# Transformer layer with index-selected attention, differential attention and gated projections

A Trainium2 kernel in raw Bass, and a series of changes to it. Each change is traced through the code, then its result is given.

The kernel normalises 256 rows of width 2048, multiplies them by `w_in` in 27 column chunks of 8 units each, runs two attention branches on the results, and ends with gated and output projections plus a residual. Weights stream by DMA through a ring of 4 slots in `raw`; ScalarE writes the rounded F32R part into `hi`, VectorE writes the remainder into `lo`, and TensorE multiplies the parts so that precision close to fp32 is kept. PSUM banks 0 to 3 hold the chunk sums in two alternating pairs, banks from `T0` hold transposes, and banks from `S0` hold scores and weighted values. GpSimd builds `ident`, the causal blocks of `bias_b`, the rotary tables and the inverse square roots. Dependencies, also between two instructions of one engine, are ordered by counting semaphores such as `lo_ready`, `unit_done`, `chunk_out` and `pool_wrote`.

## The inputs

The reference program's inputs, by name, type and shape:

~~~text
x: float32 [1, 256, 2048]
positions: int32 [1, 256]
norm_gain: float32 [1, 2048]
w_in: float32 [1, 2048, 13392]
a_q_gain: float32 [1, 128]
a_k_gain: float32 [1, 128]
b_q_gain: float32 [1, 128]
b_k_gain: float32 [1, 128]
lambda_q1: float32 [1, 128]
lambda_k1: float32 [1, 128]
lambda_q2: float32 [1, 128]
lambda_k2: float32 [1, 128]
b_subln_gain: float32 [1, 256]
w_o_a: float32 [1, 1024, 2048]
w_o_b: float32 [1, 1024, 2048]
w_out: float32 [1, 2048, 2048]
~~~

## The kernel

This version passes the check below. Parts that the changes do not touch are left out, as marked.

~~~python
from contextlib import ExitStack
import concourse.bass as bass
from concourse import mybir
from concourse.alu_op_type import AluOpType as ALU
ACT = mybir.ActivationFunctionType
F32 = mybir.dt.float32
F32R = mybir.dt.float32r
I32 = mybir.dt.int32
P = 128
D = 2048
S = 256
RT = S // P
KT = D // P
HD = 128
IDX_HEADS, IDX_DIM = 16, 64
TOPK = S // 4
A_HEADS, B_HEADS = 8, 4
NORM_EPS, SUBLN_EPS = 1e-6, 1e-5
LAMBDA_INIT = 0.2
SCALE = HD ** -0.5
IDX_SCALE = IDX_HEADS ** -0.5 * IDX_DIM ** -0.5
CW = 512
X_CUTS = (0, 256, 512, 1024, 1536, 2048)
CK = 8
RING = 4
WARM_UP = (6, 2)
KIWI = IDX_DIM + IDX_HEADS
IDX_W = (384, 384, 256 + KIWI)
IDX_BLOCKS = tuple(w // P for w in IDX_W)
A_W = A_HEADS * HD
COL = {}
_at = 0
for _name, _width in (("qa", A_W), ("ka", A_W), ("va", A_W), ("ga", A_W), ("qi", A_W), ("kiwi", KIWI),
                      ("qb", A_W), ("kb", A_W), ("vb", A_W), ("gb", A_W), ("ma", D), ("mb", D)):
    COL[_name] = _at
    _at += _width
IN_COLS = _at
C_QK, C_V, C_G, C_M = 3, 11, 15, 19
C_O = 27
U_O = C_O * CK
U_W = U_O + 8 * 4
U_END = U_W + 4 * CK
C_INDEX = C_V + 1
U_TOPK = (C_INDEX + 4) * CK
U_A = U_TOPK + CK
U_B = U_A + 4 * A_HEADS
U_OGT = U_B + 8 * B_HEADS
assert U_OGT + 16 == U_O
NEG = -1.0e30
MARK = -3.0e38
# ... lines 51 to 53 left out
ROUND = 12582912.0
PI_BELOW = 3.1415925
HALF_PI = 1.5707963267948966
def chunk_width(c):
    return IDX_W[c] if c < C_QK else CW
def chunk_bank(c):
    return 2 * ((c + 1) % 2)
def build_layer(nc, x, positions, inv_freq, norm_gain, w_in, a_q_gain, a_k_gain, b_q_gain, b_k_gain,
# ... lines 62 to 64 left out
    with ExitStack() as ctx:
        place = [-(-nc.sbuf_base // 64) * 64]
        def sb(name, shape, dt=F32, at=None):
            size = 4
            for n in shape[1:]:
                size *= n
            offset = place[0] if at is None else at
            if at is None:
                place[0] += -(-size // 64) * 64
                assert place[0] <= nc.sbuf_usable_end, (name, place[0])
            return nc.alloc_sbuf_tensor_at(name, shape, dt, offset=offset)
        def sem(name):
            return ctx.enter_context(nc.semaphore(name))
        raw = sb("raw", [P, RING, 2, CW])
        hi = sb("hi", [P, RING, 2, CW], F32R)
        lo = sb("lo", [P, RING, 2, CW], F32R)
        hT_hi = sb("hT_hi", [P, KT, S], F32R)
        hT_lo = sb("hT_lo", [P, KT, S], F32R)
        qk_at = place[0]
        qkT = sb("qkT", [P, 5 * 8, S])
        ogT_hi = sb("ogT_hi", [P, KT, S], F32R, at=qk_at)
        ogT_lo = sb("ogT_lo", [P, KT, S], F32R, at=qk_at + 4 * KT * S)
        QI, QA, KA, QB, KB = 0, 8, 16, 24, 32
        v = sb("v", [P, RT, 2 * A_W])
        g = sb("g", [P, RT, 2 * A_W])
        m = sb("m", [P, RT, 2 * D])
        xr = m[:, 0, :].rearrange("p (r d) -> p r d", r=RT)
        ident = sb("ident", [P, P])
        stage = sb("stage", [P, RT, CW])
        roped = sb("roped", [P, RT, CW])
        swapped = sb("swapped", [P, RT, CW])
        QB_COLS = 3 * P
        work_flat = [stage[:, :, :].rearrange("p r n -> p (r n)"),
                     roped[:, :, :].rearrange("p r n -> p (r n)"),
                     swapped[:, :, :].rearrange("p r n -> p (r n)")]
        masked = [work_flat[0][:, i * QB_COLS:(i + 1) * QB_COLS] for i in range(2)]
        probs = [work_flat[1][:, i * QB_COLS:(i + 1) * QB_COLS] for i in range(2)]
        probsT = [work_flat[2][:, i * QB_COLS:(i + 1) * QB_COLS] for i in range(2)]
        rel = masked + probs
        score = sb("score", [P, QB_COLS])
        bias_a = sb("bias_a", [P, QB_COLS])
        bias_b = sb("bias_b", [P, QB_COLS])
        kiT = sb("kiT", [P, S])
        w_idx = sb("w_idx", [P, RT, IDX_HEADS])
        sub_gain = sb("sub_gain", [P, 2 * HD])
        gain_rows = sb("gain_rows", [KT, P])
        gainT = sb("gainT", [P, KT])
        top8 = sb("top8", [P, 2, 8])
        pos_i = sb("pos_i", [P, RT], I32)
        pos_f = sb("pos_f", [P, RT])
        half = sb("half", [P, 8])
        small = sb("small", [P, 96])
        ss_x, ms_x, rstd = small[:, 0:2], small[:, 2:4], small[:, 4:6]
        ss_h, ms_h, r_h = small[:, 8:16], small[:, 16:24], small[:, 24:32]
        lam_s, lam_e, neg_lam = small[:, 32:34], small[:, 34:36], small[:, 36:37]
        max_s, neg_max, sum_p = small[:, 40:44], small[:, 44:48], small[:, 48:52]
        inv_p, mix = small[:, 52:56], small[:, 56:58]
        ss_o, ms_o, r_o, f_o = small[:, 60:62], small[:, 62:64], small[:, 64:66], small[:, 66:68]
        v0 = v[:, 0, :]
        gains = v0[:, 0:512].rearrange("p (i d) -> p i d", i=4)
        lams = v0[:, 512:1024].rearrange("p (i d) -> p i d", i=4)
        lam_prod = v0[:, 1024:1280].rearrange("p (i d) -> p i d", i=2)
        v1 = v[:, 1, :]
        freq = v1[:, 0:64]
        def phases(n):
            return v1[:, 64 + 128 * n:192 + 128 * n]
        ang, turns, red1, red2, red3, red4, absr, sin_t, cos_t, nsin_t = (phases(n) for n in range(10))
        kst = v1[:, 1408:1568].rearrange("p (r n) -> p r n", r=RT)
        k_cos = v1[:, 1568:1696].rearrange("p (r n) -> p r n", r=RT)
        k_swap = v1[:, 1696:1824].rearrange("p (r n) -> p r n", r=RT)
        kr = v0[:, 1280:1536].rearrange("p (r n) -> p r n", r=RT)
        tab_c = g[:, 0, 0:1024].rearrange("p (i r d) -> p i r d", i=4, r=RT)
        tab_s = g[:, 0, 1024:2048].rearrange("p (i r d) -> p i r d", i=4, r=RT)
        tab_ci = g[:, 1, 0:128].rearrange("p (r d) -> p r d", r=RT)
        tab_si = g[:, 1, 128:256].rearrange("p (r d) -> p r d", r=RT)
        ps = ctx.enter_context(nc.psum_tensor("ps", [P, 8, CW], F32))
        T0, S0 = 4, 6
        x_landed = [sem(f"x_landed_{i}") for i in range(len(X_CUTS) - 1)]
        consts_landed = sem("consts_landed")
        gain_landed = sem("gain_landed")
        raw_landed = [sem(f"raw_landed_{i}") for i in range(RING)]
        res_landed = sem("res_landed")
        out_landed = sem("out_landed")
        ident_ready = sem("ident_ready")
        causal_ready = sem("causal_ready")
        pool_wrote = sem("pool_wrote")
        hi_ready, lo_ready, unit_done = sem("hi_ready"), sem("lo_ready"), sem("unit_done")
        chunk_out, tail_out = sem("chunk_out"), sem("tail_out")
        split_T, split_hi, split_lo = sem("split_T"), sem("split_hi"), sem("split_lo")
        gainT_psum, gainT_ready = sem("gainT_psum"), sem("gainT_ready")
        reduced, sin_ready = sem("reduced"), sem("sin_ready")
        index_tables_ready, tables_ready = sem("index_tables_ready"), sem("tables_ready")
        lam_sums, lam_exps = sem("lam_sums"), sem("lam_exps")
        x_squares, rstd_ready = sem("x_squares"), sem("rstd_ready")
        h_squares, r_h_ready, rope_done = sem("h_squares"), sem("r_h_ready"), sem("rope_done")
        qk_transposed, qkT_ready = sem("qk_transposed"), sem("qkT_ready")
        idx_scores, idx_relu, idx_added = sem("idx_scores"), sem("idx_relu"), sem("idx_added")
        scores, neg_max_ready, probs_ready = sem("scores"), sem("neg_max_ready"), sem("probs_ready")
        probsT_psum, probsT_ready, heads_psum, og_ready = (sem("probsT_psum"), sem("probsT_ready"),
                                                           sem("heads_psum"), sem("og_ready"))
        mixed = sem("mixed")
        o_squares, r_o_ready = sem("o_squares"), sem("r_o_ready")
        gates_ready = sem("gates_ready")
        merged = sem("merged")
        last_rows = sem("last_rows")
        dve_wrote = sem("dve_wrote")
        block = ctx.enter_context(nc.Block())
        @block.sync
        def _(sp):
            def load_x(j):
                at = slice(X_CUTS[j], X_CUTS[j + 1])
                sp.dma_start(xr[:, :, at], x_rows[:, :, at]).then_inc(x_landed[j], 16)
            def load(slot, u, weights, k0, col, width=CW):
                if not isinstance(u, int) or u >= RING:
                    sp.wait_ge(lo_ready, u - (RING - 1))
                src = weights[0][k0 * P:(k0 + 2) * P, bass.ds(col, width)].rearrange("(k p) n -> p k n", p=P)
                sp.dma_start(raw[:, slot, :, 0:width], src).then_inc(raw_landed[slot], 16)
            def load_chunk(c, col, width=CW):
                for i in range(CK):
                    load(i % RING, c * CK + i, w_in, 2 * i, col, width)
# ... lines 185 to 209 left out
            def load_projections(n):
                for b, weights in enumerate((w_o_a, w_o_b)):
                    for i in range(4):
                        load(i, n * 8 + (U_O + 4 * b + i), weights, 2 * i, n * CW)
# ... lines 214 to 221 left out
            for n in range(3):
                sp.wait_ge(tail_out, 8 + n + 1)
                sp.dma_start(out_rows[:, :, n * CW:(n + 1) * CW],
                             g[:, :, n * CW:(n + 1) * CW]).then_inc(out_landed, 16)
            for r in range(RT):
                sp.wait_ge(tail_out, 11 + r + 1)
                sp.dma_start(out_rows[:, r, 3 * CW:4 * CW], g[:, r, 3 * CW:4 * CW]).then_inc(out_landed, 16)
            sp.wait_ge(out_landed, 5 * 16)
        @block.gpsimd
        def _(pool):
            nc.gpsimd.memset(ident[:, :], 0.0).then_inc(pool_wrote, 1)
            nc.gpsimd.memset(bias_b[:, :], 0.0).then_inc(pool_wrote, 1)
            nc.gpsimd.memset(half[:, :], -0.5).then_inc(pool_wrote, 1)
            pool.wait_ge(pool_wrote, 3)
            nc.gpsimd.affine_select(out=ident[:, :], in_=ident[:, :], compare_op=ALU.not_equal, fill=1.0,
                                    base=0, pattern=[[-1, P]], channel_multiplier=1).then_inc(ident_ready, 1)
            for start in (0, 2 * P):
                blk = bias_b[:, start:start + P]
                last = nc.gpsimd.affine_select(out=blk, in_=blk, compare_op=ALU.is_ge, fill=NEG, base=0,
                                               pattern=[[-1, P]], channel_multiplier=1)
            last.then_inc(causal_ready, 1)
            wrote = [3]
            def mark(ins):
                ins.then_inc(pool_wrote, 1)
                wrote[0] = wrote[0] + 1
            def settle():
                pool.wait_ge(pool_wrote, wrote[0])
            tt, ts = nc.gpsimd.tensor_tensor, nc.gpsimd.tensor_scalar
            def root(out, mean, total, n, width, eps):
                mark(ts(mean, total, 1.0 / n, eps, ALU.mult, ALU.add))
                settle()
                return tt(out, mean, half[:, 0:width], ALU.pow)
            pool.wait_ge(consts_landed, 11 * 16)
            mark(nc.gpsimd.tensor_copy(pos_f[:, :], pos_i[:, :]))
            settle()
            for r in range(RT):
# ... lines 258 to 273 left out
            tt(absr, turns, red1, ALU.subtract).then_inc(reduced, 1)
            pool.wait_ge(x_squares, 1)
            root(rstd, ms_x, ss_x, D, RT, NORM_EPS).then_inc(rstd_ready, 1)
            pool.wait_ge(sin_ready, 2)
            mark(ts(nsin_t, sin_t, -1.0, None, ALU.mult))
            settle()
            rows = [[t[:, r * 64:(r + 1) * 64] for t in (cos_t, nsin_t, sin_t)] for r in range(RT)]
            for r, (c_r, *s_r) in enumerate(rows):
                for b in range(2):
                    half_b = slice(b * 32, b * 32 + 32)
                    nc.gpsimd.tensor_copy(tab_ci[:, r, half_b], c_r[:, 0:64:2]).then_inc(index_tables_ready, 1)
                    nc.gpsimd.tensor_copy(tab_si[:, r, half_b], s_r[b][:, 0:64:2]).then_inc(index_tables_ready, 1)
            half_shape = [P, 4, HD // 2]
            for r, (c_r, *s_r) in enumerate(rows):
                for b in range(2):
                    half_b, other = slice(b * 64, b * 64 + 64), slice(64 - b * 64, 128 - b * 64)
# ... lines 290 to 294 left out
            for n in range(8):
                pool.wait_ge(h_squares, n + 1)
                root(r_h, ms_h, ss_h, HD, 8, NORM_EPS).then_inc(r_h_ready, 1)
            for h in range(B_HEADS):
                pool.wait_ge(o_squares, h + 1)
                root(r_o, ms_o, ss_o, 2 * HD, RT, SUBLN_EPS).then_inc(r_o_ready, 1)
        @block.tensor
        def _(pe):
            mm = nc.tensor.matmul
            def unit(u, slot, k0, s_hi, s_lo, bank, first, last, width=CW, rows_done=None):
                w_hi, w_lo = (t[:, slot, :, 0:width] for t in (hi, lo))
                pe.wait_ge(lo_ready, u + 1)
                order = [(j, r) for j in range(2) for r in range(RT)]
                if rows_done is not None:
                    order.sort(key=lambda jr: jr[1])
                for j, r in order:
                    a_hi = s_hi[:, k0 + j, r * P:(r + 1) * P]
# ... lines 312 to 319 left out
            def first_unit():
                tiles = [(j, r) for j in range(2) for r in range(RT)]
                for parts, operand, part in ((hi_ready, hT_hi, hi), (hi_ready, hT_lo, hi), (lo_ready, hT_hi, lo)):
                    pe.wait_ge(parts, 1)
                    for j, r in tiles:
                        ins = mm(ps[:, chunk_bank(0) + r, 0:IDX_W[0]], operand[:, j, r * P:(r + 1) * P],
                                 part[:, 0, j, 0:IDX_W[0]], start=part is hi and operand is hT_hi and j == 0,
                                 stop=False)
                ins.then_inc(unit_done, 1)
            def w_in_unit(c, i, bank, width=CW):
                if isinstance(c, int) and c == 0:
                    pe.wait_ge(split_lo, i + 1)
                    if i == 0:
                        first_unit()
                        return
                if i == 0 and (not isinstance(c, int) or c >= 2):
                    pe.wait_ge(chunk_out, c - 1)
                unit(c * CK + i, i % RING, 2 * i, hT_hi, hT_lo, bank, i == 0, i == CK - 1, width)
            def transpose_roped(n, blocks=4):
                pe.wait_ge(rope_done, n + 1)
                if not isinstance(n, int) or n > 0:
                    pe.wait_ge(qkT_ready, n)
                for b in range(blocks):
                    for r in range(RT):
                        o = ps[:, T0 + b // 2, (b % 2) * S + r * P:(b % 2) * S + (r + 1) * P]
                        ins = nc.tensor.transpose(o, roped[:, r, b * P:(b + 1) * P], ident[:, :])
                if isinstance(n, int) and n == C_QK - 1:
                    for r in range(RT):
                        ins = nc.tensor.transpose(ps[:, T0 + 1, r * P:(r + 1) * P], kr[:, r, :], ident[:, :])
                ins.then_inc(qk_transposed, 1)
            def transpose_step(rows, bank):
                for b in range(2):
                    for r in range(RT):
                        o = ps[:, bank, b * S + r * P:b * S + (r + 1) * P]
                        ins = nc.tensor.transpose(o, rows(b, r), ident[:, :])
                ins.then_inc(split_T, 1)
            def warm_up(count):
                for _ in range(count):
                    mm(ps[:, S0 + 1, 0:P], ident[:, :], ident[:, :], start=True, stop=True)
            pe.wait_ge(ident_ready, 1)
            warm_up(WARM_UP[0])
            pe.wait_ge(gain_landed, 16)
            nc.tensor.transpose(ps[:, 0, 0:KT], gain_rows[:, :], ident[0:KT, 0:KT]).then_inc(gainT_psum, 1)
            def transpose_x(n):
                if 256 * n in X_CUTS:
                    pe.wait_ge(x_landed[X_CUTS.index(256 * n)], 16)
                if n >= 4:
                    pe.wait_ge(split_lo, n - 3)
                transpose_step(lambda b, r: xr[:, r, (2 * n + b) * P:(2 * n + b + 1) * P], 4 + n % 4)
            transpose_x(0)
            transpose_x(1)
            warm_up(WARM_UP[1])
            for c in range(C_QK + 2):
                for i in range(CK):
                    if c == 0 and i in (1, 2, 3):
                        transpose_x(2 * i)
                        transpose_x(2 * i + 1)
                    if c == 1 and i == 0:
                        pe.wait_ge(gainT_ready, 1)
                    if c == 1 and i == 6:
                        pe.wait_ge(split_lo, 8)
                    if c >= 1 and i == 6:
                        transpose_roped(c - 1, IDX_BLOCKS[c - 1] if c <= C_QK else 4)
                    w_in_unit(c, i, chunk_bank(c), chunk_width(c))
# ... lines 384 to 390 left out
            def index_scores(four):
# ... lines 392 to 395 left out
                for pair in range(2):
                    halves = [(slice(a * IDX_DIM, (a + 1) * IDX_DIM), T0 + 2 * pair + a) for a in range(2)]
                    for rows, bank in halves:
                        mm(ps[:, bank, 0:P], qkT[rows, QI + 2 * four + pair, 0:P], kiT[rows, 0:P],
                           start=True, stop=True)
                    for rows, bank in halves:
                        ins = mm(ps[:, bank, P:P + S], qkT[rows, QI + 2 * four + pair, P:S], kiT[rows, :],
                                 start=True, stop=True)
                ins.then_inc(idx_scores, 1)
            def qk_scores(q_block, k_block, bank):
                o = ps[:, bank, :]
                mm(o[:, 0:P], qkT[:, q_block, 0:P], qkT[:, k_block, 0:P], start=True, stop=True)
                mm(o[:, P:P + S], qkT[:, q_block, P:S], qkT[:, k_block, :],
                   start=True, stop=True).then_inc(scores, 1)
            def transpose_probs(src, head):
                for b in range(3):
                    ins = nc.tensor.transpose(ps[:, T0 + head % 2, b * P:(b + 1) * P],
                                              src[:, b * P:(b + 1) * P], ident[:, :])
                ins.then_inc(probsT_psum, 1)
            def weighted_values(pT, bank, col, width):
                o = ps[:, bank, :]
                mm(o[:, 0:width], pT[:, 0:P], v[:, 0, col:col + width], start=True, stop=True)
                mm(o[:, width:2 * width], pT[:, P:2 * P], v[:, 0, col:col + width], start=True, stop=False)
                mm(o[:, width:2 * width], pT[:, 2 * P:3 * P], v[:, 1, col:col + width],
                   start=False, stop=True).then_inc(heads_psum, 1)
            for c in range(C_V, C_O):
                for i in range(CK):
                    u = c * CK + i
                    if c == C_V and i == 6:
                        transpose_roped(C_V - 1)
                    if C_INDEX <= c < C_INDEX + 4 and i == 0:
                        index_scores(c - C_INDEX)
                    if U_A <= u < U_B:
                        h, step = divmod(u - U_A, 4)
                        if step == 0:
                            if h < 2:
                                pe.wait_ge(idx_relu, IDX_HEADS)
                                pe.wait_ge(qkT_ready, C_V)
                            else:
                                pe.wait_ge(og_ready, h - 1)
                            qk_scores(QA + h, KA + h, S0 + h % 2)
                        if step == 2:
                            pe.wait_ge(probs_ready, h + 1)
                            transpose_probs(probs[h % 2], h)
                        if step == 3:
                            pe.wait_ge(probsT_ready, h + 1)
                            weighted_values(probsT[h % 2], S0 + h % 2, h * HD, HD)
                    if U_B <= u < U_OGT:
                        h, step = divmod(u - U_B, 8)
                        if step == 0:
                            pe.wait_ge(og_ready, A_HEADS + h)
                            for n in range(2):
                                qk_scores(QB + 2 * h + n, KB + 2 * h + n, S0 + n)
                        if step == 4:
                            pe.wait_ge(mixed, h + 1)
                            transpose_probs(probs[0], h)
                        if step == 5:
                            pe.wait_ge(probsT_ready, A_HEADS + h + 1)
                            weighted_values(probsT[h % 2], S0, A_W + 2 * h * HD, 2 * HD)
                    if u >= U_OGT and i % 2 == 0:
                        n = (u - U_OGT) // 2
                        pe.wait_ge(og_ready, A_HEADS + B_HEADS)
                        if n >= 2:
                            pe.wait_ge(split_lo, 8 + n - 1)
                        transpose_step(lambda b, r: g[:, r, (2 * n + b) * P:(2 * n + b + 1) * P], T0 + n % 2)
                    w_in_unit(c, i, chunk_bank(c))
            def merged_step(n, half):
                if half == 0:
                    pe.wait_ge(merged, n + 1)
                pe.wait_ge(split_lo, n * 2 + (16 + half - 1))
                transpose_step(lambda b, r: stage[:, r, (2 * half + b) * P:(2 * half + b + 1) * P], T0 + half)
            def projections(n):
                for branch in range(2):
                    for i in range(4):
                        first = isinstance(n, int)
                        if not first and branch == 0 and i >= 2:
                            merged_step(n - 1, i - 2)
                        if i == 0 and first:
                            pe.wait_ge(chunk_out, C_O - 1 + branch)
                            pe.wait_ge(split_lo, 8 + 4 * (branch + 1))
                        if i == 0 and not first:
                            pe.wait_ge(tail_out, n * 2 + (branch - 1))
                        unit(n * 8 + (U_O + 4 * branch + i), i, 8 * branch + 2 * i, ogT_hi, ogT_lo, 2 * branch,
                             i == 0, i == 3)
            projections(0)
            with pe.Fori(1, 4) as n:
# ... lines 482 to 493 left out
        def _(act):
            activation = nc.scalar.activation
            act.dma_start(gain_rows[:, :], norm_gain[0].rearrange("(k p) -> k p", p=P)).then_inc(gain_landed, 16)
            def split_hi_step(t, dst, k0, bank):
                act.wait_ge(split_T, t + 1)
                activation(dst[:, bass.ds(k0, 2), :], ps[:, bank, :].rearrange("p (k s) -> p k s", k=2),
                           ACT.Copy).then_inc(split_hi, 1)
# ... lines 501 to 503 left out
            def x_hi(t):
                act.wait_ge(split_T, t + 1)
                for b in range(2):
                    k = 2 * t + b
                    ins = activation(hT_hi[:, k, :], ps[:, 4 + t % 4, b * S:(b + 1) * S], ACT.Copy,
                                     scale=gainT[:, k:k + 1])
                ins.then_inc(split_hi, 1)
            def make_hi(u, slot, turn, width=CW):
                act.wait_ge(raw_landed[slot], turn * 16 + 16)
                if not isinstance(u, int) or u >= RING:
                    act.wait_ge(unit_done, u - (RING - 1))
                activation(hi[:, slot, :, 0:width], raw[:, slot, :, 0:width], ACT.Copy).then_inc(hi_ready, 1)
            def make_hi_ahead(c, i):
                width = chunk_width(c + (i + RING) // CK) if isinstance(c, int) else CW
                make_hi(c * CK + (i + RING), i % RING, c * 2 + (i // RING + 1), width)
            def chunk_to(c, dst, func=ACT.Copy, bank=None, width=CW):
                bank = chunk_bank(c) if bank is None else bank
                act.wait_ge(unit_done, c * CK + CK)
                for r in range(RT):
                    ins = activation(dst(r), ps[:, bank + r, 0:width], func, scale=rstd[:, r:r + 1])
                if isinstance(c, int) and c == C_QK - 1:
                    for r in range(RT):
                        ins = activation(kst[:, r, :], ps[:, bank + r, width:width + KIWI], func,
                                         scale=rstd[:, r:r + 1])
                ins.then_inc(chunk_out, 1)
            def index_chunk(n):
                if n > 0:
                    act.wait_ge(rope_done, n)
                width = IDX_BLOCKS[n] * P
                chunk_to(n, lambda r: stage[:, r, 0:width], width=width)
            def qk_chunk(n, bank):
                act.wait_ge(rope_done, n)
                chunk_to(n, lambda r: stage[:, r, :], bank=bank)
                act.wait_ge(chunk_out, n + 1)
                for r in range(RT):
                    for h in range(4):
                        at = slice(h * HD, (h + 1) * HD)
                        j = 4 * r + h
                        ins = activation(swapped[:, r, at], stage[:, r, at], ACT.Square,
                                         accum_out=ss_h[:, j:j + 1])
                ins.then_inc(h_squares, 1)
            def qkT_out(n):
                act.wait_ge(qk_transposed, n + 1)
                activation(qkT[:, bass.ds((n - C_QK) * 4 + QA, 4), :],
                           ps[:, T0:T0 + 2, :].rearrange("p a (b s) -> p (a b) s", b=2),
                           ACT.Copy).then_inc(qkT_ready, 1)
            def index_T_out(n):
                act.wait_ge(qk_transposed, n + 1)
                first, blocks = QI + sum(IDX_BLOCKS[:n]), IDX_BLOCKS[n]
                ins = activation(qkT[:, first:first + blocks, :],
                                 ps[:, T0:T0 + 2, :].rearrange("p a (b s) -> p (a b) s", b=2)[:, 0:blocks],
                                 ACT.Copy)
                if n == C_QK - 1:
                    ins = activation(kiT[:, :], ps[:, T0 + 1, 0:S], ACT.Copy)
                ins.then_inc(qkT_ready, 1)
            for u in range(CK):
                x_hi(u)
                make_hi(u, u % RING, u // RING, IDX_W[0])
            for i in range(4, CK):
                if i in (4, 6):
                    r = (i - 4) // 2
                    junk = qkT[:, 8 * r:8 * r + 8, :].rearrange("p a b -> p (a b)")
                    ins = activation(junk, xr[:, r, :], ACT.Square, accum_out=ss_x[:, r:r + 1])
                    if r == RT - 1:
                        ins.then_inc(x_squares, 1)
# ... lines 569 to 594 left out
            def exps(tile, buf, n):
                act.wait_ge(neg_max_ready, tile + 1)
                for t, at in enumerate((slice(0, P), slice(P, QB_COLS))):
                    j = 2 * n + t
                    ins = activation(probs[buf][:, at], masked[buf][:, at], ACT.Exp, scale=SCALE,
                                     bias=neg_max[:, j:j + 1], accum_out=sum_p[:, j:j + 1])
                ins.then_inc(probs_ready, 1)
            def probsT_out(head, buf):
                act.wait_ge(probsT_psum, head + 1)
                activation(probsT[buf], ps[:, T0 + buf, 0:QB_COLS], ACT.Copy).then_inc(probsT_ready, 1)
            for c in range(C_V, C_O):
                for i in range(CK):
                    u = c * CK + i
                    if i == 0:
                        if c == C_V:
                            qk_chunk(c - 1, chunk_bank(c - 1))
                        elif c <= C_G:
                            at = (c - 1 - C_V) * CW
                            chunk_to(c - 1, lambda r: v[:, r, at:at + CW])
                        elif c <= C_M:
                            at = (c - 1 - C_G) * CW
                            chunk_to(c - 1, lambda r: g[:, r, at:at + CW], ACT.Silu)
                        else:
                            at = (c - 1 - C_M) * CW
                            chunk_to(c - 1, lambda r: m[:, r, at:at + CW],
                                     ACT.Sigmoid if c == C_O - 1 else ACT.Copy)
                    if c == C_V and i == 7:
                        qkT_out(c - 1)
                    if C_INDEX <= c < C_INDEX + 4 and i % 2 == 0:
# ... lines 624 to 627 left out
                        else:
                            act.wait_ge(rope_done, C_V)
                        activation(rel[h % 4], ps[:, T0 + h % 4, 0:QB_COLS], ACT.Relu).then_inc(idx_relu, 1)
                    if U_A <= u < U_B:
                        h, step = divmod(u - U_A, 4)
# ... lines 633 to 652 left out
                    if u >= U_OGT and i % 2 == 0:
                        n = (u - U_OGT) // 2
                        split_hi_step(8 + n, ogT_hi, 2 * n, T0 + n % 2)
                        if n >= 1 and n <= 6:
                            act.wait_ge(chunk_out, C_M + n)
                            part = m[:, :, (n - 1) * CW:n * CW]
                            activation(part, part, ACT.Sigmoid).then_inc(gates_ready, 1)
                    make_hi_ahead(c, i)
            def merged_hi(n, half):
                t = n * 2 + half
                split_hi_step(t + 16, hT_hi, t * 2, T0 + half)
            def tail_hi_ahead(n, i):
                make_hi(n * 8 + (U_O + i + RING), i % RING, n * 2 + (U_O // RING + i // RING + 1))
            chunk_to(C_O - 1, lambda r: m[:, r, 7 * CW:8 * CW], ACT.Sigmoid)
            for i in range(8):
                tail_hi_ahead(0, i)
# ... lines 669 to 678 left out
        def _(dve):
            tt, stt, ts = nc.vector.tensor_tensor, nc.vector.scalar_tensor_tensor, nc.vector.tensor_scalar
            wrote = [0]
            def mark(ins):
                ins.then_inc(dve_wrote, 1)
                wrote[0] = wrote[0] + 1
            def settle():
                dve.wait_ge(dve_wrote, wrote[0])
            def split_lo_step(t, dst, src_hi, k0, bank):
                dve.wait_ge(split_hi, t + 1)
                tt(dst[:, bass.ds(k0, 2), :], ps[:, bank, :].rearrange("p (k s) -> p k s", k=2),
                   src_hi[:, bass.ds(k0, 2), :].bitcast(F32), ALU.subtract).then_inc(split_lo, 1)
            def x_lo(t):
                dve.wait_ge(split_hi, t + 1)
                for b in range(2):
                    k = 2 * t + b
                    ins = stt(hT_lo[:, k, :], ps[:, 4 + t % 4, b * S:(b + 1) * S], gainT[:, k:k + 1],
                              hT_hi[:, k, :].bitcast(F32), ALU.mult, ALU.subtract)
                ins.then_inc(split_lo, 1)
            def make_lo(u, slot, width=CW):
                dve.wait_ge(hi_ready, u + 1)
                tt(lo[:, slot, :, 0:width], raw[:, slot, :, 0:width], hi[:, slot, :, 0:width].bitcast(F32),
                   ALU.subtract).then_inc(lo_ready, 1)
            def make_lo_ahead(c, i):
                width = chunk_width(c + (i + RING) // CK) if isinstance(c, int) else CW
                make_lo(c * CK + (i + RING), i % RING, width)
            def rope_products(n, width, cos_of, sin_of, rows, cols=CW):
                heads, hw = cols // width, width // 2
                src, cos_out, sin_out = (t[:, :, 0:cols].rearrange("p r (h d) -> p r h d", d=width)
                                         for t in (stage, roped, swapped))
                if 0 in rows and not (isinstance(n, int) and n == 0):
                    dve.wait_ge(qk_transposed, n)
                for r in rows:
                    c_tab = cos_of(r).unsqueeze(1).to_broadcast([P, heads, width])
                    mark(tt(cos_out[:, r], src[:, r], c_tab, ALU.mult))
                    for b in range(2):
                        half_b, other = slice(b * hw, (b + 1) * hw), slice((1 - b) * hw, (2 - b) * hw)
                        s_tab = sin_of(r)[:, half_b].unsqueeze(1).to_broadcast([P, heads, hw])
                        mark(tt(sin_out[:, r, :, half_b], src[:, r, :, other], s_tab, ALU.mult))
            def rope_sum(cols=CW):
                settle()
                tt(roped[:, :, 0:cols], roped[:, :, 0:cols], swapped[:, :, 0:cols], ALU.add).then_inc(rope_done, 1)
            def norm_rope(n, i_tab, step):
                if step == 0:
                    if isinstance(n, int) and n == C_QK:
                        dve.wait_ge(tables_ready, 4 * RT + 1)
                    dve.wait_ge(r_h_ready, n - (C_QK - 1))
                    src = stage[:, :, :].rearrange("p r (h d) -> p (r h) d", d=HD)
                    mark(tt(src, src, r_h.unsqueeze(2).to_broadcast([P, 8, HD]), ALU.mult))
                elif step == 1:
                    settle()
                    rope_products(n, HD, lambda r: tab_c[:, bass.ds(i_tab, 1), r, :].squeeze(1),
                                  lambda r: tab_s[:, bass.ds(i_tab, 1), r, :].squeeze(1), range(RT))
                else:
                    rope_sum()
            def index_rope(n, step):
                if step == 0:
                    dve.wait_ge(index_tables_ready, 4 * RT)
                    dve.wait_ge(chunk_out, n + 1)
                    rope_products(n, IDX_DIM, lambda r: tab_ci[:, r, :], lambda r: tab_si[:, r, :], range(RT),
                                  IDX_BLOCKS[n] * P)
                if n == C_QK - 1 and step == 0:
# ... lines 741 to 745 left out
                if n == C_QK - 1 and step == 1:
                    settle()
                    for b in range(2):
                        mark(tt(kr[:, :, b * IDX_DIM:(b + 1) * IDX_DIM], k_cos, k_swap, ALU.add))
                if step == 1:
                    rope_sum(IDX_BLOCKS[n] * P)
# ... lines 752 to 781 left out
            def masked_max(buf, bank, bias, n, tile):
                dve.wait_ge(scores, tile + 1)
                for t, at in enumerate((slice(0, P), slice(P, QB_COLS))):
                    j = 2 * n + t
                    mark(nc.vector.tensor_tensor_reduce(
                        out=masked[buf][:, at], in0=ps[:, bank, at], in1=bias[:, at], scale=1.0, scalar=MARK,
                        op0=ALU.add, op1=ALU.max, accum_out=max_s[:, j:j + 1]))
                settle()
                ts(neg_max[:, 2 * n:2 * n + 2], max_s[:, 2 * n:2 * n + 2], -SCALE, None,
                   ALU.mult).then_inc(neg_max_ready, 1)
            def topk_round():
                tiles = (slice(0, P), slice(P, QB_COLS))
                settle()
                for t, at in enumerate(tiles):
                    mark(nc.vector.max(top8[:, t], score[:, at]))
                settle()
                for t, at in enumerate(tiles):
                    mark(nc.vector.match_replace(score[:, at], top8[:, t], score[:, at], MARK))
# ... lines 800 to 880 left out
            def add_residual(u, n):
                dve.wait_ge(unit_done, u)
                if n == 0:
                    dve.wait_ge(res_landed, 16)
                part = g[:, :, n * CW:(n + 1) * CW]
                bank = 2 * (n % 2)
                tt(part, ps[:, bank:bank + 2, :], part, ALU.add).then_inc(tail_out, 1)
            def gate_a(n):
                dve.wait_ge(unit_done, n * 8 + (U_O + 4))
                part = m[:, :, bass.ds(n * CW, CW)]
                tt(part, ps[:, 0:2, :], part, ALU.mult).then_inc(tail_out, 1)
            def gate_b_and_merge(n):
                dve.wait_ge(unit_done, n * 8 + (U_O + 8))
                a_part, b_part = (m[:, :, bass.ds(n * CW + b * D, CW)] for b in range(2))
                tt(b_part, ps[:, 2:4, :], b_part, ALU.mult).then_inc(tail_out, 1)
                dve.wait_ge(tail_out, n * 2 + 2)
                dve.wait_ge(split_T, n * 2 + 16)
                tt(stage[:, :, :], a_part, b_part, ALU.add).then_inc(merged, 1)
            def merged_lo(n, half):
                t = n * 2 + half
                split_lo_step(t + 16, hT_lo, hT_hi, t * 2, T0 + half)
            def tail_lo_ahead(n, i):
                make_lo(n * 8 + (U_O + i + RING), i % RING)
# ... lines 904 to 936 left out
_INS = ["x", "positions", "inv_freq", "norm_gain", "w_in", "a_q_gain", "a_k_gain", "b_q_gain", "b_k_gain",
        "lambda_q1", "lambda_k1", "lambda_q2", "lambda_k2", "b_subln_gain", "w_o_a", "w_o_b", "w_out"]
def kernel(**inputs):
# ... lines 940 to 947 left out
    for name in _INS:
        a = freqs if name == "inv_freq" else _np.ascontiguousarray(inputs[name])
        arrays[f"in_{name}"] = a
        args.append(nc.dram_tensor(f"in_{name}", a.shape, _mybir.dt.from_np(a.dtype), kind="ExternalInput").ap())
    args.append(nc.dram_tensor("out_0", (1, S, D), _mybir.dt.from_np(_np.dtype("float32")),
# ... lines 953 to 956 left out
~~~

## The check

Each version is built for the chip and then run in the instruction-level simulator with its race detector on. The run must end, and the outputs must be finite and agree with the reference within bounds. A version can fail by a data race (a PSUM bank conflict among them), a semaphore race, a deadlock, NaN or inf, wrong values, a read of memory that it has not written, or a refusal by the build. The simulator fills memory that was never written with NaN and refuses most reads of bytes that still belong to an earlier tile.

## Change 1, to the kernel above

~~~diff
--- before.py
+++ after.py
@@ -86,11 +86,19 @@
         ogT_lo = sb("ogT_lo", [P, KT, S], F32R, at=qk_at + 4 * KT * S)
         QI, QA, KA, QB, KB = 0, 8, 16, 24, 32
         v = sb("v", [P, RT, 2 * A_W])
+        g_at = place[0]
         g = sb("g", [P, RT, 2 * A_W])
+        g_r = sb("g_r", [P, RT, 2 * A_W], F32R, at=g_at)
+        m_at = place[0]
         m = sb("m", [P, RT, 2 * D])
         xr = m[:, 0, :].rearrange("p (r d) -> p r d", r=RT)
+        m_r = sb("m_r", [P, RT, 2 * D], F32R, at=m_at)
+        xr_r = m_r[:, 0, :].rearrange("p (r d) -> p r d", r=RT)
         ident = sb("ident", [P, P])
+        ident_r = sb("ident_r", [P, P], F32R)
+        stage_at = place[0]
         stage = sb("stage", [P, RT, CW])
+        stage_r = sb("stage_r", [P, RT, CW], F32R, at=stage_at)
         roped = sb("roped", [P, RT, CW])
         swapped = sb("swapped", [P, RT, CW])
         QB_COLS = 3 * P
@@ -234,7 +242,9 @@
             nc.gpsimd.memset(half[:, :], -0.5).then_inc(pool_wrote, 1)
             pool.wait_ge(pool_wrote, 3)
             nc.gpsimd.affine_select(out=ident[:, :], in_=ident[:, :], compare_op=ALU.not_equal, fill=1.0,
-                                    base=0, pattern=[[-1, P]], channel_multiplier=1).then_inc(ident_ready, 1)
+                                    base=0, pattern=[[-1, P]], channel_multiplier=1).then_inc(pool_wrote, 1)
+            pool.wait_ge(pool_wrote, 4)
+            nc.gpsimd.tensor_copy(ident_r[:, :], ident[:, :]).then_inc(ident_ready, 1)
             for start in (0, 2 * P):
                 blk = bias_b[:, start:start + P]
                 last = nc.gpsimd.affine_select(out=blk, in_=blk, compare_op=ALU.is_ge, fill=NEG, base=0,
@@ -351,7 +361,7 @@
                 for b in range(2):
                     for r in range(RT):
                         o = ps[:, bank, b * S + r * P:b * S + (r + 1) * P]
-                        ins = nc.tensor.transpose(o, rows(b, r), ident[:, :])
+                        ins = nc.tensor.transpose(o.bitcast(F32R), rows(b, r), ident_r[:, :])
                 ins.then_inc(split_T, 1)
             def warm_up(count):
                 for _ in range(count):
@@ -365,7 +375,7 @@
                     pe.wait_ge(x_landed[X_CUTS.index(256 * n)], 16)
                 if n >= 4:
                     pe.wait_ge(split_lo, n - 3)
-                transpose_step(lambda b, r: xr[:, r, (2 * n + b) * P:(2 * n + b + 1) * P], 4 + n % 4)
+                transpose_step(lambda b, r: xr_r[:, r, (2 * n + b) * P:(2 * n + b + 1) * P], 4 + n % 4)
             transpose_x(0)
             transpose_x(1)
             warm_up(WARM_UP[1])
@@ -457,13 +467,13 @@
                         pe.wait_ge(og_ready, A_HEADS + B_HEADS)
                         if n >= 2:
                             pe.wait_ge(split_lo, 8 + n - 1)
-                        transpose_step(lambda b, r: g[:, r, (2 * n + b) * P:(2 * n + b + 1) * P], T0 + n % 2)
+                        transpose_step(lambda b, r: g_r[:, r, (2 * n + b) * P:(2 * n + b + 1) * P], T0 + n % 2)
                     w_in_unit(c, i, chunk_bank(c))
             def merged_step(n, half):
                 if half == 0:
                     pe.wait_ge(merged, n + 1)
                 pe.wait_ge(split_lo, n * 2 + (16 + half - 1))
-                transpose_step(lambda b, r: stage[:, r, (2 * half + b) * P:(2 * half + b + 1) * P], T0 + half)
+                transpose_step(lambda b, r: stage_r[:, r, (2 * half + b) * P:(2 * half + b + 1) * P], T0 + half)
             def projections(n):
                 for branch in range(2):
                     for i in range(4):
~~~

The change points `transpose_step` at F32R views of `m`, `g` and `stage`, and fills a new `ident_r` from `ident` on GpSimd, with `pool_wrote` incremented by the `affine_select` that writes `ident`. Two things are to be checked: whether every later `settle()` on GpSimd waits for the last write passed to `mark`, and whether the F32R transposes into `ps` deliver the full fp32 values.

The three memsets increment `pool_wrote`, and the `affine_select` on `ident` now adds a fourth, for which `pool.wait_ge(pool_wrote, 4)` waits. The Python counter still starts at `wrote = [3]`. The next counted write is `mark(nc.gpsimd.tensor_copy(pos_f[:, :], pos_i[:, :]))`: it sets `wrote[0]` to 4, but its own increment is the fifth. The `settle()` behind it waits for 4, which the semaphore had reached before this copy was issued.

That `settle()` can therefore return with the write of `pos_f` still open, and a GpSimd instruction does not hold back the next one until it completes. A read of `pos_f` under the `for r in range(RT):` that follows, whose lines are left out, is ordered behind the `affine_select` and not behind the copy. `root` has the same shortfall on `mean`, later on the queue.

The transposes themselves are in order. `m_r`, `g_r` and `stage_r` share offsets with their fp32 tensors, and a transpose writes its input dtype uncast into the 4-byte words of `o`. The unordered pair on `pos_f` stands.

Verdict: it fails with a data race.

Result: the version failed with a data race.

~~~text
RaceCondition: Single-core race (core 0)
READ(pos_f_78) without proper synchronization with prior op WRITE(pos_f_78) which is Pool instruction #13, but this READ is only synchronized with Pool instructions through #9.
Prior Instruction I-784 :  PL TensorCopy wait:S[consts_landed]>=176 out=[dt.float32@pos_f_78_set:[[2, 128], [1, 2]]] in=[dt.int32@pos_i_77_set:[[2, 128], [1, 2]]]  update:S[pool_wrote]++1
[cut]
~~~

## Change 2, to the kernel above

~~~diff
--- before.py
+++ after.py
@@ -86,11 +86,19 @@
         ogT_lo = sb("ogT_lo", [P, KT, S], F32R, at=qk_at + 4 * KT * S)
         QI, QA, KA, QB, KB = 0, 8, 16, 24, 32
         v = sb("v", [P, RT, 2 * A_W])
+        g_at = place[0]
         g = sb("g", [P, RT, 2 * A_W])
+        g_r = sb("g_r", [P, RT, 2 * A_W], F32R, at=g_at)
+        m_at = place[0]
         m = sb("m", [P, RT, 2 * D])
         xr = m[:, 0, :].rearrange("p (r d) -> p r d", r=RT)
+        m_r = sb("m_r", [P, RT, 2 * D], F32R, at=m_at)
+        xr_r = m_r[:, 0, :].rearrange("p (r d) -> p r d", r=RT)
         ident = sb("ident", [P, P])
+        ident_r = sb("ident_r", [P, P], F32R)
+        stage_at = place[0]
         stage = sb("stage", [P, RT, CW])
+        stage_r = sb("stage_r", [P, RT, CW], F32R, at=stage_at)
         roped = sb("roped", [P, RT, CW])
         swapped = sb("swapped", [P, RT, CW])
         QB_COLS = 3 * P
@@ -145,7 +153,7 @@
         raw_landed = [sem(f"raw_landed_{i}") for i in range(RING)]
         res_landed = sem("res_landed")
         out_landed = sem("out_landed")
-        ident_ready = sem("ident_ready")
+        ident_ready, ident_made = sem("ident_ready"), sem("ident_made")
         causal_ready = sem("causal_ready")
         pool_wrote = sem("pool_wrote")
         hi_ready, lo_ready, unit_done = sem("hi_ready"), sem("lo_ready"), sem("unit_done")
@@ -234,7 +242,9 @@
             nc.gpsimd.memset(half[:, :], -0.5).then_inc(pool_wrote, 1)
             pool.wait_ge(pool_wrote, 3)
             nc.gpsimd.affine_select(out=ident[:, :], in_=ident[:, :], compare_op=ALU.not_equal, fill=1.0,
-                                    base=0, pattern=[[-1, P]], channel_multiplier=1).then_inc(ident_ready, 1)
+                                    base=0, pattern=[[-1, P]], channel_multiplier=1).then_inc(ident_made, 1)
+            pool.wait_ge(ident_made, 1)
+            nc.gpsimd.tensor_copy(ident_r[:, :], ident[:, :]).then_inc(ident_ready, 1)
             for start in (0, 2 * P):
                 blk = bias_b[:, start:start + P]
                 last = nc.gpsimd.affine_select(out=blk, in_=blk, compare_op=ALU.is_ge, fill=NEG, base=0,
@@ -351,7 +361,7 @@
                 for b in range(2):
                     for r in range(RT):
                         o = ps[:, bank, b * S + r * P:b * S + (r + 1) * P]
-                        ins = nc.tensor.transpose(o, rows(b, r), ident[:, :])
+                        ins = nc.tensor.transpose(o.bitcast(F32R), rows(b, r), ident_r[:, :])
                 ins.then_inc(split_T, 1)
             def warm_up(count):
                 for _ in range(count):
@@ -365,7 +375,7 @@
                     pe.wait_ge(x_landed[X_CUTS.index(256 * n)], 16)
                 if n >= 4:
                     pe.wait_ge(split_lo, n - 3)
-                transpose_step(lambda b, r: xr[:, r, (2 * n + b) * P:(2 * n + b + 1) * P], 4 + n % 4)
+                transpose_step(lambda b, r: xr_r[:, r, (2 * n + b) * P:(2 * n + b + 1) * P], 4 + n % 4)
             transpose_x(0)
             transpose_x(1)
             warm_up(WARM_UP[1])
@@ -457,13 +467,13 @@
                         pe.wait_ge(og_ready, A_HEADS + B_HEADS)
                         if n >= 2:
                             pe.wait_ge(split_lo, 8 + n - 1)
-                        transpose_step(lambda b, r: g[:, r, (2 * n + b) * P:(2 * n + b + 1) * P], T0 + n % 2)
+                        transpose_step(lambda b, r: g_r[:, r, (2 * n + b) * P:(2 * n + b + 1) * P], T0 + n % 2)
                     w_in_unit(c, i, chunk_bank(c))
             def merged_step(n, half):
                 if half == 0:
                     pe.wait_ge(merged, n + 1)
                 pe.wait_ge(split_lo, n * 2 + (16 + half - 1))
-                transpose_step(lambda b, r: stage[:, r, (2 * half + b) * P:(2 * half + b + 1) * P], T0 + half)
+                transpose_step(lambda b, r: stage_r[:, r, (2 * half + b) * P:(2 * half + b + 1) * P], T0 + half)
             def projections(n):
                 for branch in range(2):
                     for i in range(4):
~~~

The change points `transpose_step` at F32R views of `m`, `g` and `stage`, and fills a new `ident_r` from `ident` on GpSimd behind a new semaphore `ident_made`. Two things are to be checked: whether the F32R transposes into `ps` deliver the full fp32 values, and whether `ident_ready` rises only after both `ident` and `ident_r` are complete.

`m_r`, `g_r` and `stage_r` are placed at `m_at`, `g_at` and `stage_at`, each read from `place[0]` just before `sb` gives that offset to the fp32 tensor, with equal shapes. The diff uses them only as transpose sources, so TensorE reads the fp32 words that were written through `xr`, `g` and `stage`, behind the unchanged waits on `x_landed`, `og_ready` and `merged`. Data and `ident_r` are both F32R, so the operand types agree. The PSUM page of the Trainium skill says that a transpose writes its input dtype uncast. `o.bitcast(F32R)` names the same 4-byte words that `x_hi`, `x_lo` and `split_hi_step` read as fp32, so the values arrive whole.

The `affine_select` increments `ident_made` on completion, and `pool.wait_ge(ident_made, 1)` holds the copy until then. The copy's completion raises `ident_ready`, and 0.0 and 1.0 are exact in F32R. `pe.wait_ge(ident_ready, 1)` stands ahead of the first `warm_up`, so both identities are complete there. `pool_wrote` still stands at 3 where `wrote = [3]` begins.

Verdict: it passes the check.

Result: the version passed the check.

## Change 3, on top of change 2

~~~diff
--- before.py
+++ after.py
@@ -85,7 +85,9 @@
         ogT_hi = sb("ogT_hi", [P, KT, S], F32R, at=qk_at)
         ogT_lo = sb("ogT_lo", [P, KT, S], F32R, at=qk_at + 4 * KT * S)
         QI, QA, KA, QB, KB = 0, 8, 16, 24, 32
+        v_at = place[0]
         v = sb("v", [P, RT, 2 * A_W])
+        v_r = sb("v_r", [P, RT, 2 * A_W], F32R, at=v_at)
         g_at = place[0]
         g = sb("g", [P, RT, 2 * A_W])
         g_r = sb("g_r", [P, RT, 2 * A_W], F32R, at=g_at)
@@ -99,7 +101,9 @@
         stage_at = place[0]
         stage = sb("stage", [P, RT, CW])
         stage_r = sb("stage_r", [P, RT, CW], F32R, at=stage_at)
+        roped_at = place[0]
         roped = sb("roped", [P, RT, CW])
+        roped_r = sb("roped_r", [P, RT, CW], F32R, at=roped_at)
         swapped = sb("swapped", [P, RT, CW])
         QB_COLS = 3 * P
         work_flat = [stage[:, :, :].rearrange("p r n -> p (r n)"),
@@ -107,6 +111,7 @@
                      swapped[:, :, :].rearrange("p r n -> p (r n)")]
         masked = [work_flat[0][:, i * QB_COLS:(i + 1) * QB_COLS] for i in range(2)]
         probs = [work_flat[1][:, i * QB_COLS:(i + 1) * QB_COLS] for i in range(2)]
+        probs_r = [roped_r[:, :, :].rearrange("p r n -> p (r n)")[:, i * QB_COLS:(i + 1) * QB_COLS] for i in range(2)]
         probsT = [work_flat[2][:, i * QB_COLS:(i + 1) * QB_COLS] for i in range(2)]
         rel = masked + probs
         score = sb("score", [P, QB_COLS])
@@ -141,6 +146,7 @@
         k_cos = v1[:, 1568:1696].rearrange("p (r n) -> p r n", r=RT)
         k_swap = v1[:, 1696:1824].rearrange("p (r n) -> p r n", r=RT)
         kr = v0[:, 1280:1536].rearrange("p (r n) -> p r n", r=RT)
+        kr_r = v_r[:, 0, 1280:1536].rearrange("p (r n) -> p r n", r=RT)
         tab_c = g[:, 0, 0:1024].rearrange("p (i r d) -> p i r d", i=4, r=RT)
         tab_s = g[:, 0, 1024:2048].rearrange("p (i r d) -> p i r d", i=4, r=RT)
         tab_ci = g[:, 1, 0:128].rearrange("p (r d) -> p r d", r=RT)
@@ -242,9 +248,7 @@
             nc.gpsimd.memset(half[:, :], -0.5).then_inc(pool_wrote, 1)
             pool.wait_ge(pool_wrote, 3)
             nc.gpsimd.affine_select(out=ident[:, :], in_=ident[:, :], compare_op=ALU.not_equal, fill=1.0,
-                                    base=0, pattern=[[-1, P]], channel_multiplier=1).then_inc(ident_made, 1)
-            pool.wait_ge(ident_made, 1)
-            nc.gpsimd.tensor_copy(ident_r[:, :], ident[:, :]).then_inc(ident_ready, 1)
+                                    base=0, pattern=[[-1, P]], channel_multiplier=1).then_inc(ident_ready, 1)
             for start in (0, 2 * P):
                 blk = bias_b[:, start:start + P]
                 last = nc.gpsimd.affine_select(out=blk, in_=blk, compare_op=ALU.is_ge, fill=NEG, base=0,
@@ -352,10 +356,10 @@
                 for b in range(blocks):
                     for r in range(RT):
                         o = ps[:, T0 + b // 2, (b % 2) * S + r * P:(b % 2) * S + (r + 1) * P]
-                        ins = nc.tensor.transpose(o, roped[:, r, b * P:(b + 1) * P], ident[:, :])
+                        ins = nc.tensor.transpose(o.bitcast(F32R), roped_r[:, r, b * P:(b + 1) * P], ident_r[:, :])
                 if isinstance(n, int) and n == C_QK - 1:
                     for r in range(RT):
-                        ins = nc.tensor.transpose(ps[:, T0 + 1, r * P:(r + 1) * P], kr[:, r, :], ident[:, :])
+                        ins = nc.tensor.transpose(ps[:, T0 + 1, r * P:(r + 1) * P].bitcast(F32R), kr_r[:, r, :], ident_r[:, :])
                 ins.then_inc(qk_transposed, 1)
             def transpose_step(rows, bank):
                 for b in range(2):
@@ -419,8 +423,8 @@
                    start=True, stop=True).then_inc(scores, 1)
             def transpose_probs(src, head):
                 for b in range(3):
-                    ins = nc.tensor.transpose(ps[:, T0 + head % 2, b * P:(b + 1) * P],
-                                              src[:, b * P:(b + 1) * P], ident[:, :])
+                    ins = nc.tensor.transpose(ps[:, T0 + head % 2, b * P:(b + 1) * P].bitcast(F32R),
+                                              src[:, b * P:(b + 1) * P], ident_r[:, :])
                 ins.then_inc(probsT_psum, 1)
             def weighted_values(pT, bank, col, width):
                 o = ps[:, bank, :]
@@ -446,7 +450,7 @@
                             qk_scores(QA + h, KA + h, S0 + h % 2)
                         if step == 2:
                             pe.wait_ge(probs_ready, h + 1)
-                            transpose_probs(probs[h % 2], h)
+                            transpose_probs(probs_r[h % 2], h)
                         if step == 3:
                             pe.wait_ge(probsT_ready, h + 1)
                             weighted_values(probsT[h % 2], S0 + h % 2, h * HD, HD)
@@ -458,7 +462,7 @@
                                 qk_scores(QB + 2 * h + n, KB + 2 * h + n, S0 + n)
                         if step == 4:
                             pe.wait_ge(mixed, h + 1)
-                            transpose_probs(probs[0], h)
+                            transpose_probs(probs_r[0], h)
                         if step == 5:
                             pe.wait_ge(probsT_ready, A_HEADS + h + 1)
                             weighted_values(probsT[h % 2], S0, A_W + 2 * h * HD, 2 * HD)
~~~

The change moves `transpose_roped` and `transpose_probs` to F32R views with `ident_r`, and lets the `affine_select` on `ident` increment `ident_ready` in place of the copy into `ident_r`. Two things are to be checked: whether `roped_r`, `kr_r` and `probs_r` name the same bytes as `roped`, `kr` and `probs`, and whether `ident_r` holds the identity whenever a transpose reads it.

`v_at` and `roped_at` are taken from `place[0]` directly before `v` and `roped` are allocated, and `sb` uses that same value as their offset. `kr` is columns 1280 to 1536 of row 0 of `v`, and `kr_r` is the same slice of `v_r`. `probs` and `probs_r` flatten `roped` and `roped_r` alike and cut at `i * QB_COLS`. The three pairs name the same bytes.

`ident_r` is declared without `at=`, so its 512 bytes per partition are its own and share nothing with `ident`. The kernel at the top has no such tensor; the version it starts from introduced it with one writer, `nc.gpsimd.tensor_copy(ident_r[:, :], ident[:, :])`, and this diff removes that line. `ident_ready` now rises when the `affine_select` has written `ident`.

TensorE passes `pe.wait_ge(ident_ready, 1)`, runs `warm_up(WARM_UP[0])` and the `gain_rows` transpose on `ident`, and waits for `x_landed[0]`. Then `transpose_x(0)` enters `transpose_step`, whose first transpose reads `ident_r[:, :]`. Those bytes have never been written.

Verdict: it reads memory that it has not written, or goes out of bounds.

Result: the version read memory that it had not written, or went out of bounds.

~~~text
RuntimeError: Attempt to read data for sbuf tensor ident_r_64 (id: 21) accessed memory that's uninitialized
~~~
